# A change to a kernel

A Trainium2 kernel in Tile. Each change is traced through the code before it is run; then its result is given, and at the end why.

## The inputs

From the reference program:

~~~python
D_MODEL = 2048
BATCH = 1
SEQ = 512
DEPTH = 1
CHUNK = 64
Q_BLOCK = 128
HEAD_DIM = 128
N_HEADS = 4
BRANCH_W = N_HEADS * HEAD_DIM
N_BRANCH = 3
LEFT_CHUNKS = 8
BAND = (LEFT_CHUNKS + 1) * CHUNK
MAX_REL = 128
N_REL = 2 * MAX_REL + 1
QKVG_COLS = N_BRANCH * 4 * BRANCH_W
IN_COLS = QKVG_COLS + N_HEADS + N_BRANCH * D_MODEL
EPS = 1e-6
NEG = -1e30
kernel_name = "hybrid_fox_chunkrel_stickbreak_gated"
_drawn_inputs = setup_inputs
def setup_inputs(seed: int = 0) -> dict:
    key = jax.random.key(seed)
    ks = jax.random.split(key, 10)
    f32 = jnp.float32
    x = jax.random.normal(ks[0], (BATCH, SEQ, D_MODEL), f32)
    norm_g = 1.0 + 0.02 * jax.random.normal(ks[1], (DEPTH, D_MODEL), f32)
    w_in = jax.random.normal(ks[2], (DEPTH, D_MODEL, IN_COLS), f32) * D_MODEL ** -0.5
    b_f = 3.0 + 0.1 * jax.random.normal(ks[3], (DEPTH, N_HEADS), f32)
    b_gate = 0.02 * jax.random.normal(ks[4], (DEPTH, N_BRANCH * D_MODEL), f32)
    qk_norm_g = 1.0 + 0.02 * jax.random.normal(ks[5], (DEPTH, 4, HEAD_DIM), f32)
    rel_bias = 0.5 * jax.random.normal(ks[6], (DEPTH, N_HEADS, N_REL), f32)
    w_up = jax.random.normal(ks[7], (DEPTH, N_BRANCH, BRANCH_W, D_MODEL), f32) * BRANCH_W ** -0.5
    w_out = jax.random.normal(ks[8], (DEPTH, D_MODEL, D_MODEL), f32) * D_MODEL ** -0.5
    return {"x": x, "norm_g": norm_g, "w_in": w_in, "b_f": b_f, "b_gate": b_gate,
            "qk_norm_g": qk_norm_g, "rel_bias": rel_bias, "w_up": w_up, "w_out": w_out}
def setup_inputs(seed=0):
    import zlib
    import numpy as np
    out = dict(_drawn_inputs(seed))
    spreads = {}
    factors = {'norm_g': 7.098, 'b_f': 22.229, 'b_gate': 8.0, 'qk_norm_g': 8.0, 'rel_bias': 3.167}
    for name, (base, spread) in spreads.items():
        noise = np.random.default_rng([zlib.crc32(name.encode()), seed]).standard_normal(out[name].shape)
        drawn = base * np.exp(spread * noise) if base else spread * noise
        out[name] = __import__('jax').numpy.asarray(drawn.astype(out[name].dtype))
    for name, factor in factors.items():
        out[name] = (out[name] * factor).astype(out[name].dtype)
    return out
~~~

## The kernel

This version passes the check below. Parts that the changes do not touch are left out, as marked.

~~~python
import math
from contextlib import ExitStack
import concourse.bass as bass
import concourse.tile as tile
from concourse import mybir
from concourse._compat import with_exitstack
F32 = mybir.dt.float32
F32R = mybir.dt.float32r
BF16 = mybir.dt.bfloat16
AF = mybir.ActivationFunctionType
ALU = mybir.AluOpType
AX = mybir.AxisListType
P = 128
S = 512
D = 2048
HD = 128
NH = 4
W = 512
NB = 3
KT = D // P
QB = S // P
DT = D // P
UK = 8
CH = 4
NQ = 4
HS = S // 2
EPS = 1e-6
NEG = -1e30
WARM = 42
SCALE = HD ** -0.5
LA = 2
A, B, C = 0, 1, 2
Q, K, V, G = 0, 1, 2, 3
PE, ACT, DVE = 0, 1, 2
MARGIN = 0.25
class Event:
    def __init__(self, t=None):
        self.t = t
class Slots:
    def __init__(self, n, kept=0):
        self.free, self.kept = [0.0] * n, kept
class Task:
    def __init__(self, gen, slack, ready):
        self.gen, self.slack, self.ready = gen, slack, ready
        self.prev, self.fin = None, 0.0
        self.engine = self.cost = self.due = self.wait = None
class Flow:
    LATE = (0.3, 0.12, 0.12)
    def __init__(self):
        self.clock = [0.0] * 3
        self.idle = [0.0] * 3
        self.now = self.fin = 0.0
        self.tasks = []
    def set(self, event):
        event.t = self.fin
    def give(self, slots, n=1):
        slots.free += [self.fin] * n
    def spawn(self, gen, slack, ready=None):
        task = Task(gen, slack, self.now if ready is None else ready)
        self.tasks.append(task)
        self.advance(task)
    def advance(self, task):
        while True:
            self.ready = task.ready
            w = task.wait
            if w is None:
                w = next(task.gen, None)
                if w is None:
                    self.tasks.remove(task)
                    task.engine = None
                    return
            task.wait = w
            if isinstance(w, Event):
                if w.t is None:
                    return
                task.ready = max(task.ready, w.t)
            elif callable(w):
                if not w():
                    return
            elif isinstance(w[0], Slots):
                slots, n = w
                if len(slots.free) < n + (slots.kept if task.slack > 1 else 0):
                    return
                slots.free.sort()
                task.ready = max(task.ready, slots.free[n - 1])
                del slots.free[:n]
            else:
                task.engine, task.cost = w[:2]
                if task.engine != task.prev:
                    task.ready = max(task.ready, task.fin)
                    if task.engine == PE:
                        task.ready += MARGIN
                task.due = w[2] if len(w) > 2 else task.ready + task.slack
                return
            task.wait = None
    def run(self):
        while self.tasks:
            best = None
            for t in list(self.tasks):
                if t.engine is None:
                    self.advance(t)
            for t in self.tasks:
                if t.engine is not None:
                    key = (max(self.clock[t.engine], t.ready), t.due)
                    if best is None or key < best[0]:
                        best = key, t
            assert best is not None, [
                (t.gen.__qualname__.split(".")[-1], t.gen.gi_frame.f_lineno,
                 (len(t.wait[0].free), t.wait[1]) if isinstance(t.wait, tuple) else "event") for t in self.tasks]
            (start, _), t = best
            e = t.engine
            self.idle[e] += start - self.clock[e]
            self.now = start
            self.clock[e] = start + t.cost
            t.ready = self.clock[e]
            self.fin = t.fin = self.clock[e] + self.LATE[e]
            t.prev = e
            t.engine = t.wait = None
            self.advance(t)
def mm_us(n, x=1):
    return x * max(0.115, n / 2400 + 0.0133)
def act_us(n, x=1):
    return x * (0.075 + 0.00095 * n)
def dve_us(n, x=1):
    return x * (0.1 + 0.00105 * n)
@with_exitstack
def hybrid_kernel(
    ctx: ExitStack,
    tc: tile.TileContext,
    xT: bass.AP,
    xn: bass.AP,
    consts: bass.AP,
    w_col: bass.AP,
    b_gate: bass.AP,
    rel: bass.AP,
    w_up: bass.AP,
    w_out: bass.AP,
    out: bass.AP,
):
    nc = tc.nc
    PS = bass.MemoryType.PSUM
    cp = ctx.enter_context(tc.tile_pool(name="cp", bufs=1))
    xp = ctx.enter_context(tc.tile_pool(name="xp", bufs=NX))
    wp = ctx.enter_context(tc.tile_pool(name="wp", bufs=3))
    tp = ctx.enter_context(tc.tile_pool(name="tp", bufs=NT))
    sp = ctx.enter_context(tc.tile_pool(name="sp", bufs=8))
    dp = ctx.enter_context(tc.tile_pool(name="dp", bufs=1, space=bass.MemoryType.DRAM))
    pa = ctx.enter_context(tc.tile_pool(name="pa", bufs=4, space=PS))
    pt = ctx.enter_context(tc.tile_pool(name="pt", bufs=4, space=PS))
    uid = [0]
    def nm(s):
        uid[0] += 1
        return f"{s}_{uid[0]}"
    flow = Flow()
    spawn, set_, give = flow.spawn, flow.set, flow.give
    t2s, atts, raws, xps = Slots(NT, KEPT), Slots(4), Slots(NR), Slots(NX)
    accs = Slots(4)
    def t2(s, dt=F32):
        return tp.tile([P, S], dt, tag="t2", name=nm(s))
    def small(s):
        return sp.tile([P, 1], F32, tag="small", name=nm(s))
    def acc():
        return pa.tile([P, S], F32, tag="acc", name=nm("acc"))
    def att():
        return pt.tile([P, S], F32, tag="att", name=nm("att"))
    def f(ap):
        return ap.bitcast(F32)
    def blk(i):
        return slice(i * P, (i + 1) * P)
    LH, RH = slice(0, HS), slice(HS, S)
    def two(ap):
        return ap.rearrange("p (h s) -> p h s", h=2)
    class Parts:
        def __init__(self, s, ev=None):
            self.t = xp.tile([P, 2, 2, HS], F32R, tag="x", name=nm(s))
            self.hi, self.lo = self.t[:, :, 0, :], self.t[:, :, 1, :]
            self.ev = ev or [Event(), Event()]
        def half(self, i):
            return self.t[:, i, 0, :], self.t[:, i, 1, :], self.ev[i]
        def block(self, tb):
            t = self.t[:, tb // 2, :, (tb % 2) * P:(tb % 2 + 1) * P]
            return t[:, 0, :], t[:, 1, :]
    def pair_of(name, dt=F32R):
        return t2(name + "h", dt), t2(name + "l", dt)
    def split(hi, lo, src, n, ev=None, due=(), hi_ev=None):
        yield (ACT, act_us(n), *due)
        nc.scalar.activation(hi, src, AF.Copy)
        if hi_ev is not None:
            set_(hi_ev)
        yield (DVE, dve_us(n), *due)
        nc.vector.tensor_sub(lo, src, f(hi))
        if ev is not None:
            set_(ev)
    def minus(to, a, b):
        nc.vector.scalar_tensor_tensor(to, a, -1.0, b, op0=ALU.mult, op1=ALU.subtract)
    def mm3(ps, lh, ll, rh, rl, start, stop, more=False):
        nc.tensor.matmul(ps, lh, rh, start=start, stop=False, skip_group_check=more)
        nc.tensor.matmul(ps, lh, rl, start=False, stop=False, skip_group_check=more)
        nc.tensor.matmul(ps, ll, rh, start=False, stop=stop, skip_group_check=more)
    def mm(ps, w, x, start=False, stop=False, more=False):
        nc.tensor.matmul(ps, w, x, start=start, stop=stop, skip_group_check=more)
    line = [0.0, 0.0]
    def landing(ready, kb):
        line[0] = max(line[0], ready) + 0.5
        line[1] = max(line[1], line[0] + 1.0) + kb / 370.0
        return line[1] + 1.5
    def fetch(to, src, ready, kb):
        nc.sync.dma_start(to, src)
        return Event(landing(ready, kb))
    def add_up(to, src, ready, kb):
        nc.gpsimd.dma_start(to, src, accum_op=ALU.add)
        line[1] = max(line[1], ready + 1.0) + kb / 170.0
        return Event(line[1] + 2.5)
    def stored(slots, n, kb):
        slots.free += [landing(flow.fin, kb)] * n
    nc.scalar.preload_act_table_set("natural_log_exp_and_others")
    small_in = cp.tile([P, consts.shape[1]], F32, name="small_in")
    nc.scalar.dma_start(small_in, consts)
    gn = small_in[:, 0:KT]
    gqk = small_in[:, KT:KT + 4]
    bfc = small_in[:, KT + 4:KT + 5]
    wf = small_in[:, KT + 5:].rearrange("p (k h) -> p k h", h=NH)
    epsc = cp.tile([P, 1], F32, name="epsc")
    nc.gpsimd.memset(epsc, EPS)
    nhepsc = cp.tile([P, 1], F32, name="nhepsc")
    nc.gpsimd.memset(nhepsc, -0.5 * EPS)
    tmpc = t2("tmpc")
    onef, zerof, nu_f = tmpc[:, blk(0)], tmpc[:, blk(1)], tmpc[:, blk(2)]
    nc.gpsimd.memset(onef, 1.0)
    nc.gpsimd.memset(zerof, 0.0)
    identf = cp.tile([P, P], F32, name="identf")
    nc.gpsimd.affine_select(out=identf, in_=onef, pattern=[[1, P]], base=0, channel_multiplier=-1,
                            compare_op=ALU.is_equal, fill=0.0)
    identb = cp.tile([P, P], BF16, name="identb")
    nc.vector.tensor_copy(identb, identf)
    mska = cp.tile([P, P], BF16, name="mska")
    nc.gpsimd.affine_select(out=nu_f, in_=zerof, pattern=[[-1, P]], base=0, channel_multiplier=1,
                            compare_op=ALU.is_ge, fill=NEG)
    nc.vector.tensor_copy(mska, nu_f)
    mskc = cp.tile([P, P], F32, name="mskc")
    nc.gpsimd.affine_select(out=mskc, in_=zerof, pattern=[[-1, P]], base=0, channel_multiplier=1,
                            compare_op=ALU.is_gt, fill=NEG)
    gq = cp.tile([P, 4], F32, name="gq")
    nc.vector.tensor_copy(gq, gqk)
    for c in (0, 2):
        nc.vector.tensor_scalar_mul(gq[:, c:c + 1], gqk[:, c:c + 1], SCALE)
    junk = cp.tile([P, P], F32, name="junk")
    rstd = cp.tile([P, QB], F32, name="rstd")
    rstd_ev = Event()
    t2s.free = [0.0] * (NT - 1) + [8.0]
    ctx.enter_context(tc.manual_schedule(engines={mybir.EngineType.PE, mybir.EngineType.Activation,
                                                  mybir.EngineType.DVE}))
    units = []
    side = {}
    def at(u, g, slack=5.0):
        side.setdefault(u, []).append((g, slack))
    class Unit:
        def __init__(self, mms, after=None, shape=(2, S), srcs=()):
            self.shape, self.mms, self.after, self.srcs = list(shape), mms, after, srcs
            self.ready_hi, self.ready, self.there, self.raw = Event(), Event(), Event(), None
        def load(self):
            for s in self.srcs:
                yield raws, 1
                self.raw = raw_tile(self.shape)
                self.there.t = fetch(self.raw, s, flow.ready, 256 * self.shape[0]).t
        def split_done(self):
            give(raws)
    def raw_tile(shape=(2, S)):
        return wp.tile([P] + list(shape), F32, tag="raw", name=nm("raw"), bufs=NR)
    def prep(u):
        n = u.shape[0] * S
        u.hi = wp.tile([P] + u.shape, F32R, tag="wh", name=nm("wh"), bufs=LA + 1)
        u.lo = wp.tile([P] + u.shape, F32R, tag="wl", name=nm("wl"), bufs=LA + 1)
        yield u.there
        yield from split(u.hi, u.lo, u.raw, n, u.ready, hi_ev=u.ready_hi)
        u.split_done()
    def products(u, ps, kts, tbs, block, first=False, last=False, bank=None, done=None, outer=False):
        for group in [[tb] for tb in tbs] if outer else [tbs]:
            if bank is not None:
                for tb in group:
                    yield bank[0], 1
                    ps[tb] = bank[1]()
            for j, kt in enumerate(kts):
                for tb in group:
                    yield lambda: block(kt, tb) is not None
                    h, lo, ev = block(kt, tb)
                    yield ev
                    yield PE, mm_us(S, 2)
                    mm(ps[tb], h, u.hi[:, j, :], first and j == 0)
                    mm(ps[tb], lo, u.hi[:, j, :])
            yield u.ready
            for j, kt in enumerate(kts):
                for tb in group:
                    yield PE, mm_us(S)
                    mm(ps[tb], block(kt, tb)[0], u.lo[:, j, :], stop=last and j == len(kts) - 1)
            if last:
                for tb in group:
                    spawn(done(tb), 1.0, flow.fin)
    raw_hi = [Event() for _ in range(KT)]
    raw_ev = [Event() for _ in range(KT)]
    scaled, f_used = [Event() for _ in range(KT)], [Event() for _ in range(KT)]
    used_g = [Event() for _ in range(UK)]
    x1 = [Parts("x1", [raw_ev[k], Event()]) for k in range(UK)]
    x2 = [Parts("x2", [raw_ev[k + UK]] * 2) for k in range(UK)]
    xs = x1 + x2
    t23 = [None] * UK
    t4 = [None] * (UK // 2)
    xraw, x_in = [None] * KT, [Event() for _ in range(KT)]
    first_ps = att()
    atts.free.pop()
    nc.vector.memset(first_ps, 0.0)
    for _ in range(WARM):
        nc.tensor.matmul(first_ps[:, :P], identb, identb, start=True, stop=True)
    xps.free.clear()
    xnat = [xp.tile([P, 2, S], F32, tag="x", name=nm("xn")) for _ in range(UK)]
    give(xps, NX - 3 * UK)
    n_in = [Event() for _ in range(NQ * QB)]
    ssq = cp.tile([P, QB, NQ], F32, name="ssq")
    def prep_x(kt):
        due = (5.0 + 3.2 * kt,)
        yield x_in[kt]
        x = xraw[kt]
        if kt < 2:
            g = gn[:, kt:kt + 1]
            yield (ACT, act_us(S), *due)
            nc.scalar.activation(xs[kt].hi, two(x), AF.Copy, scale=g)
            set_(raw_hi[kt])
            yield (DVE, dve_us(S), *due)
            nc.vector.scalar_tensor_tensor(xs[kt].lo, two(x), g, f(xs[kt].hi), op0=ALU.mult, op1=ALU.subtract)
            set_(raw_ev[kt])
            yield (DVE, 0.5, due[0] + 5.0)
            nc.vector.tensor_scalar_mul(x, x, g)
            set_(scaled[kt])
            return
        if kt < 10:
            yield (DVE, 0.5, *due)
            nc.vector.tensor_scalar_mul(x, x, gn[:, kt:kt + 1])
        else:
            yield (ACT, 0.65, *due)
            nc.scalar.activation(x, x, AF.Copy, scale=gn[:, kt:kt + 1])
        set_(scaled[kt])
        yield from split(xs[kt].hi, xs[kt].lo, two(x), S, raw_ev[kt], due, raw_hi[kt])
    def rsqrt(y, ms, n, tmp, size):
        t, w, v = tmp
        yield ACT, act_us(size)
        nc.scalar.activation(t, ms, AF.Ln, bias=epsc, scale=1.0 / n)
        yield ACT, act_us(size)
        nc.scalar.activation(v, ms, AF.Identity, bias=nhepsc, scale=-0.5 / n)
        yield ACT, act_us(size)
        nc.scalar.activation(t, t, AF.Exp, scale=-0.5)
        yield ACT, act_us(size)
        nc.scalar.activation(w, t, AF.Square)
        yield DVE, dve_us(size)
        nc.vector.tensor_mul(w, w, v)
        yield DVE, dve_us(size)
        nc.vector.scalar_tensor_tensor(y, w, 1.5, t, op0=ALU.add, op1=ALU.mult)
    rd = dp.tile([QB, P], F32, name="rd")
    def norm_x():
        for i in range(NQ * QB):
            yield n_in[i]
            yield ACT, 0.75, 12.0 + 1.5 * i
            x = xnat[i // 2][:, i % 2, :]
            nc.scalar.activation(x, x, AF.Square, accum_out=ssq[:, i // NQ, i % NQ:i % NQ + 1])
        give(xps, UK)
        small_n = cp.tile([P, 4, QB], F32, name="small_n")
        m, tmp = small_n[:, 0, :], [small_n[:, i, :] for i in range(1, 4)]
        yield DVE, 0.2
        nc.vector.tensor_reduce(m, ssq, axis=AX.X, op=ALU.add)
        yield from rsqrt(rstd, m, D, tmp, QB)
        set_(rstd_ev)
        nc.sync.dma_start(rd.rearrange("b p -> p b"), rstd)
    def combos(k):
        due = (70.0 + 3 * k,)
        late = (80.0 + 3 * k,)
        for kt in (k, k + UK):
            yield raw_ev[kt]
            yield f_used[kt]
        a, b = xraw[k], xraw[k + UK]
        q = dve_us(HS)
        yield (DVE, q, *due)
        nc.vector.tensor_sub(a[:, LH], a[:, LH], a[:, RH])
        yield (DVE, q, *due)
        nc.vector.tensor_sub(a[:, RH], b[:, RH], a[:, RH])
        yield (DVE, q, *due)
        minus(b[:, RH], b[:, RH], a[:, LH])
        yield (DVE, q, *due)
        minus(b[:, LH], b[:, RH], b[:, LH])
        yield xps, 1
        t23[k] = Parts("t23")
        h, lo, ev = t23[k].half(0)
        yield from split(h, lo, b[:, RH], HS, ev, late)
        h, lo, ev = t23[k].half(1)
        yield from split(h, lo, a[:, RH], HS, ev, late)
        if k % 2 == 0:
            yield xps, 1
            t4[k // 2] = Parts("t4")
            set_(t4_ev[k // 2])
        yield t4_ev[k // 2]
        h, lo, ev = t4[k // 2].half(k % 2)
        yield from split(h, lo, b[:, LH], HS, ev, late)
        give(t2s)
        yield used_g[k]
        h, lo, ev = x1[k].half(1)
        yield from split(h, lo, a[:, LH], HS, ev, late)
        give(t2s)
    t4_ev = [Event() for _ in range(UK // 2)]
    def strassen_ops(x1, x2, t23, t4):
        def part(ts, i):
            def go(k, tb):
                t = ts[k]
                return t and (*t.block(2 * i + tb), t.ev[i])
            return go
        def quarter(k, tb):
            t = t4[k // 2]
            return t and (*t.block(2 * (k % 2) + tb), t.ev[k % 2])
        return {1: part(x1, 0), 2: part(x2, 0), 3: part(x2, 1), 5: part(x1, 1), 6: part(t23, 0), 7: part(t23, 1),
                4: quarter}
    class Product(Unit):
        def __init__(self, task, p, c):
            super().__init__(task.mms_of(p, c))
            self.task, self.p, self.c = task, p, c
        def load(self):
            task, p, c = self.task, self.p, self.c
            if p in (3, 6):
                return
            yield raws, 1
            self.raw = raw_tile()
            first, more = {1: ((0, 0), None), 2: ((0, 1), None), 4: ((1, 1), None),
                           5: ((1, 1), (1, 0)), 7: ((0, 0), (1, 0))}[p]
            ev = fetch(self.raw, task.src(*first, c), flow.ready, 512)
            if more is not None:
                ev = add_up(self.raw, task.src(*more, c), ev.t, 512)
            self.there.t = ev.t
            if p == 5:
                for q in (6, 3):
                    task.unit(q, c).raw = self.raw
        def split_done(self):
            if self.p in (3, 4, 7):
                give(raws)
            elif self.p in (1, 2):
                spawn(self.sum_up(), 4.0)
        def sum_up(self):
            task, c = self.task, self.c
            own, after = (5, 6) if self.p == 1 else (6, 3)
            to = task.unit(own, c)
            yield to.ready
            yield DVE, dve_us(2 * S)
            nc.vector.tensor_add(to.raw, to.raw, self.raw)
            give(raws)
            set_(task.unit(after, c).there)
    PLAIN = [(p, c) for p in (5, 1, 6, 7, 4, 2, 3) for c in range(CH)]
    class Strassen:
        def __init__(self, src, ops, done, order=PLAIN, other=(), rest=None):
            self.src, self.ops, self.done, self.rest = src, ops, done, rest
            self.order, self.other = order, other
            self.ps, self.ev = {}, {}
            self.v, self.u, self.u2, self.u3 = ([None, None] for _ in range(4))
            self.units = [Product(self, p, c) for p, c in order]
        def unit(self, p, c):
            return self.units[self.order.index((p, c))]
        def event(self, *key):
            return self.ev.setdefault(key, Event())
        def mms_of(self, p, c):
            own = [x for q, x in self.order if q == p]
            first, last = c == own[0], c == own[-1]
            slots, new = (atts, att) if p in self.other else (accs, acc)
            def go(u):
                ps = self.ps.setdefault(p, [None, None])
                if first:
                    yield slots, 2
                    ps[:] = new(), new()
                yield from products(u, ps, (2 * c, 2 * c + 1), (0, 1), self.ops[p], first, last,
                                    done=lambda tb: self.after(p, tb, slots), outer=last)
            return go
        def left(self, name, tb, op):
            if self.rest is None:
                set_(self.event(name, tb))
                return
            yield t2s, 1
            r = t2("xr")
            yield fetch(r, self.rest(name, tb), flow.now, 256)
            yield DVE, dve_us(S)
            op(r)
            give(t2s)
            set_(self.event(name, tb))
        def after(self, p, tb, slots):
            ps = self.ps[p][tb]
            v, u, u2, u3 = self.v, self.u, self.u2, self.u3
            add, sub = nc.vector.tensor_add, nc.vector.tensor_sub
            d = DVE, dve_us(S)
            def finished(name, c):
                spawn(self.done(name, tb, c), 1.0, flow.fin)
            if p in (1, 5):
                yield t2s, 1
                c = t2("v" if p == 5 else "u")
                yield ACT, act_us(S)
                nc.scalar.activation(c, ps, AF.Copy)
                (v if p == 5 else u)[tb] = c
                give(slots)
                set_(self.event(p, tb))
            elif p == 6:
                yield self.event(1, tb)
                yield t2s, 1
                u2[tb] = t2("s")
                yield d
                add(u2[tb], u[tb], ps)
                give(slots)
                set_(self.event(6, tb))
                spawn(self.left("c11", tb, lambda r: add(u[tb], u[tb], r)), 4.0, flow.fin)
            elif p == 7:
                yield self.event(6, tb)
                yield t2s, 1
                u3[tb] = t2("w")
                yield d
                add(u3[tb], u2[tb], ps)
                give(slots)
                yield self.event(5, tb)
                yield d
                add(u2[tb], u2[tb], v[tb])
                spawn(self.left("c12", tb, lambda r: add(u2[tb], u2[tb], r)), 4.0, flow.fin)
                yield d
                minus(v[tb], u3[tb], v[tb])
                spawn(self.left("c21", tb, lambda r: sub(u3[tb], r, u3[tb])), 4.0, flow.fin)
                spawn(self.left("c22", tb, lambda r: add(v[tb], v[tb], r)), 4.0, flow.fin)
                yield self.event("c22", tb)
                finished("c22", v[tb])
            elif p == 4:
                yield self.event("c21", tb)
                yield d
                (minus if self.rest is None else sub)(u3[tb], u3[tb], ps)
                give(slots)
                finished("c21", u3[tb])
            elif p == 2:
                yield self.event("c11", tb)
                yield d
                add(u[tb], u[tb], ps)
                give(slots)
                finished("c11", u[tb])
            else:
                yield self.event("c12", tb)
                yield d
                add(u2[tb], u2[tb], ps)
                give(slots)
                finished("c12", u2[tb])
# ... lines 545 to 547 left out
    fd, fd2 = dp.tile([4, NH, S], F32, name="fd"), dp.tile([NH, S], F32, name="fd2")
    def forget_bias():
        T = S // 32
        lf = cp.tile([P, 5 * T], F32, name="lf")
# ... lines 552 to 585 left out
    def tri(name, dt=F32):
        t = [t2(name, dt) for _ in range(3)]
        return [t[0], t[1][:, :S - P], t[2][:, :S - 2 * P], t[1][:, S - P:]]
    heads = []
    class Head:
        def __init__(self, n, h, last=False):
            self.n, self.h, self.last = n, h, last
            self.prev = heads[-1] if heads else None
            heads.append(self)
            self.hl = [None] * QB
            self.c, self.t, self.ev, self.count = [None] * QB, {}, {}, {}
        def event(self, *key):
            return self.ev.setdefault(key, Event())
        def nth(self, key, n):
            self.count[key] = self.count.get(key, 0) + 1
            return self.count[key] == n
        def got(self, tb, c, src):
            yield rstd_ev
            yield ACT, act_us(S)
            nc.scalar.activation(c, src, AF.Copy, scale=rstd[:, tb:tb + 1])
            self.c[tb] = c
            set_(self.event("c", tb))
        def all_there(self):
            for tb in range(QB):
                yield self.event("c", tb)
        def taken(self):
            if self.nth("taken", 4):
                give(t2s, QB)
        def norms(self):
            yield from self.all_there()
            t = sp.tile([P, 5, 2 * QB], F32, tag="norms", name=nm("norms"), bufs=2)
# ... lines 617 to 623 left out
            for r in (K, Q):
                for tb in range(QB):
                    i = r * QB + tb
                    yield ACT, 0.25
                    c = self.c[tb][:, blk(r)]
                    nc.scalar.activation(c, c, AF.Copy, scale=y[:, i:i + 1])
                set_(self.event("n", r))
        def turned(self, r):
            yield PE, 0.11 * QB
            ps = att()
            for tb in range(QB):
                nc.tensor.transpose(ps[:, blk(tb)], self.c[tb][:, blk(r)], identf)
            self.taken()
            return ps
        def qk(self, r):
# ... lines 639 to 647 left out
            if self.n == C:
                yield from split(h, lo, ps, S)
            else:
                i = 2 * self.n + r
                g = gq[:, i:i + 1]
                yield ACT, act_us(S)
                nc.scalar.activation(h, ps, AF.Copy, scale=g)
                yield DVE, dve_us(S)
                nc.vector.scalar_tensor_tensor(lo, ps, g, f(h), op0=ALU.mult, op1=ALU.subtract)
            give(atts)
            set_(self.event("p", r))
        def values(self):
# ... lines 660 to 663 left out
            for tb in range(QB):
                c = self.c[tb][:, blk(V)]
                yield ACT, act_us(P)
                nc.scalar.activation(h[:, blk(tb)], c, AF.Copy)
                yield DVE, dve_us(P)
                nc.vector.tensor_sub(lo[:, blk(tb)], c, f(h[:, blk(tb)]))
            self.taken()
            set_(self.event("v"))
        def gate(self):
            yield from self.all_there()
            yield t2s, 1
            yield atts, 1
            ps = yield from self.turned(G)
            yield ACT, act_us(S)
            self.t[G] = t2("g")
            nc.scalar.activation(self.t[G], ps, AF.Copy)
            give(atts)
            set_(self.event(G))
        def parts_of(self, j):
            if j < 3:
                yield t2s, 2
                h, lo = pair_of("a")
                self.hl[j] = [t[:, :S - j * P] for t in (h, lo)]
                if j == 1:
                    self.hl[3] = [t[:, S - P:] for t in (h, lo)]
                set_(self.event("hl", j))
            else:
                yield self.event("hl", 1)
        def soft_start(self):
# ... lines 693 to 695 left out
            if n == A:
# ... lines 697 to 699 left out
                yield ev
                yield DVE, dve_us(2 * S)
                nc.vector.tensor_tensor_scan(b, b, b, 0.0, op0=ALU.add, op1=ALU.max)
                set_(self.event("b"))
# ... lines 704 to 711 left out
        def soft_scores(self, i):
# ... lines 713 to 725 left out
            done = self.nth("s", QB)
            yield DVE, dve_us(m) + 0.15
            b = self.bias[:, :m] if n == A else self.bias[:, S - m:]
            nc.vector.tensor_tensor_reduce(out=p, in0=ps, in1=b, scale=1.0, scalar=-3e38, op0=ALU.add, op1=ALU.max,
                                           accum_out=mx)
            nc.vector.tensor_scalar_mul(mx, mx, -1.0)
            give(atts)
            yield ACT, act_us(m) + 0.25
            nc.scalar.activation(p, p, AF.Exp, bias=mx, accum_out=sm)
            if done:
                give(t2s, 5)
            yield DVE, 0.16
            nc.vector.reciprocal(sm, sm)
            yield ACT, act_us(m) + 0.1
            nc.scalar.activation(p, p, AF.Copy, scale=sm)
            set_(self.event("s", i))
        def soft_trans(self, j):
# ... lines 743 to 752 left out
            if self.nth("t", QB):
                give(t2s, 3)
            yield from split(*self.hl[j], ps[:, j * P:], S - j * P, self.event("a", j))
            give(atts)
        def turn(self):
            if self.prev is not None:
                yield self.prev.event("o", QB - 1)
        def stick_start(self):
            yield from self.turn()
            yield t2s, 3
            self.p = tri("p")[::-1]
            set_(self.event("room"))
        def stick_scores(self, i):
# ... lines 766 to 775 left out
            z = self.p[i]
            yield ACT, act_us(m)
            nc.scalar.activation(z, ps, AF.Copy, scale=SCALE)
            give(atts)
            yield DVE, dve_us(P)
            nc.vector.tensor_add(z[:, blk(i)], z[:, blk(i)], mskc)
            yield t2s, 1
            t = t2("lk")[:, :m]
            yield DVE, dve_us(m)
            nc.vector.scalar_tensor_tensor(t, z, -1.0, z, op0=ALU.mult, op1=ALU.min)
            yield ACT, act_us(m)
            nc.scalar.activation(t, t, AF.Exp)
            yield ACT, act_us(m)
            nc.scalar.activation(t, t, AF.Ln, bias=1.0)
            yield DVE, dve_us(m)
            nc.vector.scalar_tensor_tensor(t, z, 0.0, t, op0=ALU.max, op1=ALU.add)
            yield DVE, dve_us(2 * m)
            back = t[:, ::-1]
            nc.vector.tensor_tensor_scan(back, back, back, 0.0, op0=ALU.add, op1=ALU.max)
            yield DVE, dve_us(m)
            nc.vector.tensor_sub(z, z, t)
            give(t2s)
            yield ACT, act_us(m)
            nc.scalar.activation(z, z, AF.Exp)
            set_(self.event("s", i))
        def silu(self):
# ... lines 802 to 804 left out
            y = self.y = t2("y")
            a, v = (ACT, act_us(S)), (DVE, dve_us(S))
            yield a
            nc.scalar.activation(y, g, AF.Abs)
# ... lines 809 to 820 left out
        def av(self, j):
# ... lines 822 to 839 left out
            yield self.event("g")
            yield DVE, dve_us(S)
            nc.vector.tensor_mul(self.y, self.y, self.o)
            give(atts)
            set_(self.event("y"))
            if not self.last:
                yd[self.n, self.h] = dp.tile([P, S], F32, name=nm("yd"))
# ... lines 847 to 863 left out
    def group(n, h):
        return n * NH + h
    def gate_group(i):
        return NB * NH + i
    def brow(i):
        yield t2s, 1
        b = brows[i] = t2("bg")
        brow_ev[i].t = fetch(b, b_gate[i:i + 1, :].to_broadcast([P, S]), flow.now, 256).t
    brows, brow_ev, brow_used = {}, {i: Event() for i in range(NB * NQ)}, {}
    def spill(i, tb, c, src):
        yield brow_ev[i]
        yield rstd_ev
        yield DVE, dve_us(S)
        nc.vector.scalar_tensor_tensor(c, src, rstd[:, tb:tb + 1], brows[i], op0=ALU.mult, op1=ALU.add)
        brow_used[i] = brow_used.get(i, 0) + 1
        if brow_used[i] == QB:
            give(t2s)
        key = (i // NQ, i % NQ, tb)
        gl[key] = dp.tile([P, S], F32, name=nm("gl"))
        nc.sync.dma_start(gl[key], c)
        stored(t2s, 1, 256)
    def quad(parts, g, done, early=False):
        ps = [None] * QB
        tbs = range(QB)
        def block(kt, tb):
            h, lo = xs[kt].block(tb)
            return h, lo, raw_ev[kt]
        def mms(kts):
            def go(u):
                first, last = kts[0] == 0, kts[-1] == KT - 1
                if not early or last:
                    bank = (accs, acc) if first else None
                    yield from products(u, ps, kts, tbs, block, first, last, bank, done=lambda tb: done(tb, ps[tb]),
                                        outer=first or last)
                    if not early:
                        for kt in kts:
                            if kt < UK:
                                set_(used_g[kt])
                else:
                    if first:
                        yield accs, QB
                        ps[:] = [acc() for _ in tbs]
                    for part in range(3):
                        if part == 2:
                            yield u.ready
                        for j, kt in enumerate(kts):
                            yield (raw_hi[kt], raw_ev[kt], raw_ev[kt])[part]
                            yield PE, mm_us(S, QB)
                            w = u.lo if part == 2 else u.hi
                            for tb in tbs:
                                mm(ps[tb], block(kt, tb)[part == 1], w[:, j, :], kt + part == 0)
                if early and (kts[-1] + 1) % 4 == 0:
                    four = range(kts[-1] - 3, kts[-1] + 1)
                    for kt in four:
                        yield scaled[kt]
                    yield PE, 0.97
                    for j, kt in enumerate(four):
                        nc.tensor.matmul(first_ps[32 * j:32 * j + NH, :], wf[:, kt, :], xraw[kt],
                                         start=kt < 4, stop=kt >= KT - 4, tile_position=(0, 32 * j))
                    for kt in four:
                        set_(f_used[kt])
            return go
        def src(kts):
            w = w_col[g, kts[0] // 2]
            return w if len(kts) == 2 else w[:, kts[0] % 2:kts[0] % 2 + 1, :]
        return [Unit(mms(k), shape=(len(k), S), srcs=[src(k)]) for k in parts]
    def take_f():
        yield t2s, 1
        yield ACT, act_us(S)
        v = t2("f")
        nc.scalar.activation(v, first_ps, AF.Copy)
        give(atts)
        for j in range(4):
            nc.sync.dma_start(fd[j], v[32 * j:32 * j + NH, :])
        stored(t2s, 1, 16)
        f_ev.t = flow.fin + 3.0
    def first_head():
        hd = Head(C, 0)
        def done(tb, ps):
            yield t2s, 1
            yield from hd.got(tb, t2("c"), ps)
            give(accs)
        units.extend(quad([[0], [1]] + [[k, k + 1] for k in range(2, KT, 2)], group(C, 0), done, True))
        units[-1].after = take_f
        u0 = len(units)
        at(u0 - 2, lambda: brow(0))
        def gates_done(tb, ps):
            yield t2s, 1
            c = t2("c")
            yield from spill(0, tb, c, ps)
            give(accs)
        units.extend(quad([[k, k + 1] for k in range(0, KT, 2)], gate_group(0), gates_done))
        at(u0 + OFF["fb"], forget_bias)
# ... lines 957 to 962 left out
        def done(name, tb, c):
            if name in ("c11", "c12"):
                return spill(i, tb + 2 * (name == "c12"), c, c)
            return hd.got(tb + 2 * (name == "c22"), c, c)
        def src(m, half, c):
            return w_col[groups[m], CH * half + c]
# ... lines 969 to 979 left out
    def freed(slots, n, event=None):
        def go():
            slots.free += [flow.fin] * n
            if event is not None:
                set_(event)
            return
            yield
        return go
    for u, n in ((end - 20, UK), (end - 12, UK), (end - 8, UK // 2), (end, UK)):
        at(u, freed(xps, n))
    def split_y(i):
        def go():
# ... lines 992 to 997 left out
            else:
                yield t2s, 1
                t = t2("yr")
                yield fetch(t, yd[n, h], flow.now, 256)
            yield from split(ys[i].hi, ys[i].lo, two(t), S, y_ev[i])
            give(t2s)
        return go
    for i in range(NB * NH - 1):
        at(end - 17 + i, split_y(i))
    at(end + 1, split_y(NB * NH - 1))
    sig, sig_ev = {}, {}
    def gates_of(n, g, tb):
        yield last_head.event("hl", 2)
        yield t2s, 1
        t = sig[n, g, tb] = t2("sg")
        yield fetch(t, gl[n, g, tb], flow.now, 256)
        yield last_head.event("g")
        yield ACT, act_us(S) + 0.1
        nc.scalar.activation(t, t, AF.Sigmoid)
        set_(sig_ev[n, g, tb])
    merged, merged_ev = {}, {}
    def up_units(g, b):
        n = (C, B, A)[b]
        ps = [None] * QB
        for tb in range(QB):
            sig_ev[n, g, tb] = Event()
            merged_ev[b, g, tb] = Event()
        def taken(tb):
            yield sig_ev[n, g, tb]
            t = sig[n, g, tb]
            yield DVE, dve_us(S)
            nc.vector.tensor_mul(t, ps[tb], t)
            give(accs)
            if b == 0:
                merged[g, tb] = t
            else:
                yield merged_ev[b - 1, g, tb]
                yield DVE, dve_us(S)
                nc.vector.tensor_add(merged[g, tb], merged[g, tb], t)
                give(t2s)
            set_(merged_ev[b, g, tb])
        def mms(i):
            def block(k, tb):
                y = b * NH + 2 * i + k
                return ys[y] and (*ys[y].block(tb), y_ev[y])
            def go(u):
                yield from products(u, ps, (0, 1), range(QB), block, i == 0, i == 1, None if i else (accs, acc),
                                    done=taken, outer=True)
            return go
        return [Unit(mms(i), srcs=[w_up[g, b, i]]) for i in range(2)]
    m1, m2, m23, m4 = [None] * UK, [None] * UK, [None] * UK, [None] * (UK // 2)
    m4_ev = [Event() for _ in range(UK // 2)]
    kept_m, m1_ev, mus = {}, [Event() for _ in range(UK)], {}
    def turned_m(g, i):
        for tb in range(QB):
            yield merged_ev[NB - 1, g, tb]
        yield atts, 1
        yield PE, 0.11 * QB
        ps = att()
        for tb in range(QB):
            nc.tensor.transpose(ps[:, blk(tb)], merged[g, tb][:, blk(i)], identf)
        turns[g] = turns.get(g, 0) + 1
        if turns[g] == QB:
            give(t2s, QB)
        yield t2s, 1
        yield ACT, act_us(S)
        m = t2("m")
        nc.scalar.activation(m, ps, AF.Copy)
        give(atts)
        k = 4 * g + i
        if k < UK:
            kept_m[k] = m
            spawn(merged_a(k, m), 4.0, flow.fin)
        else:
            spawn(merged_b(k - UK, m), 3.0, flow.fin)
    turns = {}
    def merged_a(k, a):
        yield DVE, dve_us(HS)
        nc.vector.tensor_sub(a[:, RH], a[:, LH], a[:, RH])
        yield xps, 1
        m1[k] = Parts("m1", [m1_ev[k]] * 2)
        yield from split(m1[k].hi, m1[k].lo, two(a), S, m1_ev[k])
    def merged_b(k, b):
        a = kept_m[k]
        yield m1_ev[k]
        yield t2s, 1
        t = t2("mt")
        if k % 2 == 0:
            yield t2s, 1
            mus[k // 2] = t2("mu")
        u = mus[k // 2][:, RH if k % 2 else LH]
        q = DVE, dve_us(HS)
        yield q
        minus(t[:, LH], b[:, RH], a[:, RH])
        yield q
        minus(t[:, RH], t[:, LH], a[:, LH])
        give(t2s)
        yield q
        minus(u, t[:, LH], b[:, LH])
        yield xps, 1
        ev = Event()
        m23[k] = Parts("m23", [ev, ev])
        yield from split(m23[k].hi, m23[k].lo, two(t), S, ev)
        give(t2s)
        if k % 2 == 0:
            yield xps, 1
            m4[k // 2] = Parts("m4")
            set_(m4_ev[k // 2])
        yield xps, 1
        ev = Event()
        m2[k] = Parts("m2", [ev, ev])
        yield from split(m2[k].hi, m2[k].lo, two(b), S, ev)
        give(t2s)
        yield m4_ev[k // 2]
        h, lo, ev = m4[k // 2].half(k % 2)
        yield from split(h, lo, u, HS, ev)
        if k % 2:
            give(t2s)
    for g in (0, 2, 1, 3):
        for b in range(NB):
            for tb in range(QB):
                at(len(units) - 3 + tb // 2, lambda n=(C, B, A)[b], g=g, tb=tb: gates_of(n, g, tb))
            units.extend(up_units(g, b))
        for i in range(QB):
            at(len(units) - 1, lambda g=g, i=i: turned_m(g, i))
    for b in range(NB):
        at(len(units) - 2 * (NB - 1 - b), freed(xps, NH))
    mops = strassen_ops(m1, m2, m23, m4)
    def out_task(i):
        where = dict(c11=(0, 0), c12=(2, 0), c21=(0, 1), c22=(2, 1))
        def place(name, tb):
            b, q = where[name]
            return b + tb, 2 * i + q
        def done(name, tb, c):
            yield ACT, 0.05
            nc.scalar.dma_start(out[place(name, tb)[0], place(name, tb)[1]], c)
            stored(t2s, 1, 256)
        def rest(name, tb):
            return xn[place(name, tb)[0], place(name, tb)[1]]
        def src(m, half, c):
            return w_out[2 * i + m, CH * half + c]
        order, other = PLAIN, ()
        if i == 0:
            order = [(p, c) for cs in ((0, 1), (2, 3)) for p in (5, 1, 6) for c in cs]
            order += PLAIN[3 * CH:]
            other = (6,)
        return Strassen(src, mops, done, order, other, rest).units
    for i in range(2):
        units.extend(out_task(i))
    def loads():
        def x(kt):
            yield t2s, 1
            xraw[kt] = t2("x")
            x_in[kt].t = fetch(xraw[kt], xT[kt], 0.0, 256).t
        def n(i):
            n_in[i].t = fetch(xnat[i // 2][:, i % 2, :], xn[i // NQ, i % NQ], 0.0, 256).t
        order = [("x", 0), ("w", 0), ("x", 1), ("w", 1), ("x", 2), ("x", 3), ("w", 2)] + [("n", i) for i in range(4)]
        order += [("x", 4), ("x", 5), ("w", 3)] + [("n", i) for i in range(4, 8)]
        order += [("x", 6), ("x", 7), ("w", 4)] + [("n", i) for i in range(8, 12)]
        order += [("x", 8), ("x", 9), ("w", 5)] + [("n", i) for i in range(12, 16)]
        for i in range(6, 9):
            order += [("x", 2 * i - 2), ("x", 2 * i - 1), ("w", i)]
        for kind, i in order:
            if kind == "x":
                yield from x(i)
            elif kind == "n":
                n(i)
            else:
                yield from units[i].load()
        for u in units[9:]:
            yield from u.load()
    def stream():
        for i, u in enumerate(units):
            for g, slack in side.pop(i, ()):
                spawn(g(), slack, flow.fin)
            for j in range(LA + 1) if i == 0 else (i + LA,):
                if j < len(units):
                    spawn(prep(units[j]), 2.5, flow.fin)
            yield u.ready_hi
            yield from u.mms(u)
            if u.after is not None:
                spawn(u.after(), 0.0, flow.fin)
    line[0] = 0.8
    flow.fin = 5.0
    spawn(loads(), 0.0, 0.0)
    for kt in range(KT):
        spawn(prep_x(kt), 5.0)
    spawn(norm_x(), 5.0)
    for k in range(UK):
        spawn(combos(k), 5.0)
    spawn(stream(), 1e9)
    flow.run()
    assert not side, side
NT = 20
KEPT = 1
NX = 28
NR = 7
OFF = dict(cs=4, ct=12, co=14, s=8, t=14, o=16, s1=3, t1=4, o1=5, fb=8)
_OUT = (QB, NQ, P, S)
def kernel(**inputs):
    import numpy as np
    import concourse.bacc as bacc
    from concourse.bass_utils import run_bass_kernel_spmd
    g = {k: np.ascontiguousarray(v) for k, v in inputs.items()}
    w = g["w_in"][0]
    nq = NB * 4 * W
    def chunks(a, rows):
        return a.reshape(rows // (2 * P), 2, P, -1, S).transpose(3, 0, 2, 1, 4)
    heads = w[:, :nq].reshape(D, NB, 4, NH, HD).transpose(0, 1, 3, 2, 4).reshape(D, nq)
    w_col = chunks(np.concatenate([heads, w[:, nq + NH:]], axis=1), D)
    bf = np.repeat(g["b_f"][0], P // NH).reshape(P, 1)
    consts = [g["norm_g"][0].reshape(KT, P).T, g["qk_norm_g"][0].T, bf,
              w[:, nq:nq + NH].reshape(KT, P, NH).transpose(1, 0, 2).reshape(P, KT * NH)]
    rel = g["rel_bias"][0]
    at = np.clip(np.arange(P)[:, None] + S - P - np.arange(S)[None, :], -128, 128) + 128
    arrays = {
        "xT": g["x"][0].T.reshape(DT, P, S),
        "xn": g["x"][0].reshape(QB, P, DT // NQ, S).transpose(0, 2, 1, 3),
        "consts": np.concatenate(consts, axis=1),
        "w_col": w_col,
        "b_gate": g["b_gate"][0].reshape(NB * NQ, S),
        "rel": rel[:, at],
        "w_up": np.stack([chunks(u, W) for u in g["w_up"][0][::-1]], axis=1),
        "w_out": chunks(g["w_out"][0], D),
    }
    arrays = {k: np.ascontiguousarray(v) for k, v in arrays.items()}
    nc = bacc.Bacc("TRN2", target_bir_lowering=False, num_devices=1)
    args = [nc.dram_tensor(f"in_{k}", v.shape, mybir.dt.from_np(v.dtype), kind="ExternalInput").ap()
            for k, v in arrays.items()]
    args.append(nc.dram_tensor("out_0", _OUT, F32, kind="ExternalOutput").ap())
    with tile.TileContext(nc, schedule_with_timeline_sim=True) as tc:
        hybrid_kernel(tc, *args)
    r = run_bass_kernel_spmd(nc, [{f"in_{k}": v for k, v in arrays.items()}], core_ids=[0])
    o = np.asarray(r.results[0]["out_0"])
    return np.ascontiguousarray(o.transpose(0, 2, 1, 3).reshape(1, S, D))
~~~

## The check

Each version is built for the chip and then run in the instruction-level simulator with its race detector on. The run must end, and the outputs must be finite and agree with the reference within bounds. A version can fail by a data race, a semaphore race, a deadlock, NaN or inf, wrong values, a read of memory that it has not written, or a refusal by the build. The simulator fills memory that was never written with NaN and refuses most reads of bytes that still belong to an earlier tile. Tile gives a tile its slot at its first write; tiles of one tag take their slots in the order in which the code first writes them, while other ready work may be reordered; a deadlock over slots is found when the kernel is built. The race detector takes semaphore waits and drains, with what follows from them, as order. Queue order serves between TensorE's matmuls and transposes, except in the row-tile case below; on another engine it does not order a compute instruction's write after an earlier compute instruction's read, whatever the distance. It also counts as data races, when nothing orders them, two engines on one PSUM bank and 32-partition quadrant, reads included; two matmuls from different row tiles of one tiling mode into one bank and quadrant; and two Pool instructions in which different Q7 cores both read or both write the same 16 partitions, the cores being counted from each operand's start partition. A wait on an engine's compute instruction covers its earlier compute instructions. Most reads of SBUF or PSUM bytes last written under another tensor's name are refused, padding included.

## Change 1, to the kernel above

~~~diff
--- before.py
+++ after.py
@@ -154,7 +154,7 @@
     flow = Flow()
     spawn, set_, give = flow.spawn, flow.set, flow.give
     t2s, atts, raws, xps = Slots(NT, KEPT), Slots(4), Slots(NR), Slots(NX)
-    accs = Slots(4)
+    accs, wls = Slots(4), Slots(LA)
     def t2(s, dt=F32):
         return tp.tile([P, S], dt, tag="t2", name=nm(s))
     def small(s):
@@ -270,9 +270,15 @@
     def prep(u):
         n = u.shape[0] * S
         u.hi = wp.tile([P] + u.shape, F32R, tag="wh", name=nm("wh"), bufs=LA + 1)
-        u.lo = wp.tile([P] + u.shape, F32R, tag="wl", name=nm("wl"), bufs=LA + 1)
         yield u.there
-        yield from split(u.hi, u.lo, u.raw, n, u.ready, hi_ev=u.ready_hi)
+        yield ACT, act_us(n)
+        nc.scalar.activation(u.hi, u.raw, AF.Copy)
+        set_(u.ready_hi)
+        yield wls, 1
+        u.lo = wp.tile([P] + u.shape, F32R, tag="wl", name=nm("wl"), bufs=LA)
+        yield DVE, dve_us(n)
+        nc.vector.tensor_sub(u.lo, u.raw, f(u.hi))
+        set_(u.ready)
         u.split_done()
     def products(u, ps, kts, tbs, block, first=False, last=False, bank=None, done=None, outer=False):
         for group in [[tb] for tb in tbs] if outer else [tbs]:
@@ -1175,6 +1181,7 @@
                     spawn(prep(units[j]), 2.5, flow.fin)
             yield u.ready_hi
             yield from u.mms(u)
+            give(wls)
             if u.after is not None:
                 spawn(u.after(), 0.0, flow.fin)
     line[0] = 0.8
@@ -1191,7 +1198,7 @@
 NT = 20
 KEPT = 1
 NX = 28
-NR = 7
+NR = 8
 OFF = dict(cs=4, ct=12, co=14, s=8, t=14, o=16, s1=3, t1=4, o1=5, fb=8)
 _OUT = (QB, NQ, P, S)
 def kernel(**inputs):
~~~

### Trace

1. The diff, in order.
 - `accs, wls = Slots(4), Slots(LA)`: a scheduler counter of 2 for tag "wl".
 - `prep`: `split` is written out inline. `yield wls, 1` stands between the ACT copy and the DVE subtraction, and `u.lo` is allocated after it with `bufs=LA` (2 slots, was 3). Tag "wh" keeps 3.
 - `stream`: `give(wls)` after `yield from u.mms(u)`.
 - `NR = 7` becomes 8: tag "raw" gets 8 buffers, and `raws` counts 8.

2. Space. A "wl" slot is 2 x 512 x 4 = 4096 bytes per partition, and a "raw" slot is [P, 2, 512] F32, also 4096. One is removed and one added in pool `wp`. Units of shape [1, S] do not change the slot maximum. The total is unchanged.

3. The inlined split. The old body was ACT copy, `set_(hi_ev)`, DVE `tensor_sub(lo, src, f(hi))`, `set_(ev)`. The new one has the same operands: `u.raw` F32 and `f(u.hi)` F32 in SBUF, `u.lo` F32R in SBUF. `due` was empty before, and both yields still give two-element tuples. Values do not change. `yield wls, 1` has a `Slots` in place 0, so `advance` takes the slot branch.

4. Is `u.lo` read before it exists? `products` reads `u.lo[:, j, :]` only after `yield u.ready`. The early branch of `quad` has `if part == 2: yield u.ready` and then `w = u.lo if part == 2 else u.hi`, so parts 0 and 1 do not touch the attribute. `set_(u.ready)` follows the subtraction. Each read finds written bytes under its own name.

5. Are takes and gives balanced? `stream` spawns one `prep` per unit: j = 0, 1, 2 at i = 0, then i + 2. It gives one slot after each unit. Unit 0 gives the slot that unit 2 needs, unit 1 that of unit 3, and the last unit's give has no taker. All three kinds of `mms` (products, Strassen `go`, early quad) issue all `u.lo` matmuls before returning; `spawn(done(tb), ...)` reads only PSUM. Part of `stages` is left out, but all units pass through this one loop.

6. Can the third "wl" tile be first written before a reader of the first is in the code? Unit 2's subtraction follows `yield wls, 1`, which finds nothing until `give(wls)` runs after unit 0's last matmul was emitted. So the release waited on covers only earlier instructions, and Tile puts the wait of DVE on TensorE. The WAR is closed with a semaphore rather than queue order. A middle trip: unit 40 streaming holds one slot and 41 the other; 42 has hi only, in the third "wh" slot, and gets lo after 40. The last unit finds its predecessor's predecessor released.

7. Can units i+1 and i+2 hold both slots while i, now streaming, has none? That would stop the flow: i waits for `ready`, and only the end of i gives. At the start preps 0, 1, 2 wait on `there`. `loads` fetches w0, w1, w2 in that order, so their times rise; the hi copies are picked by (start, due), and unit 0 is earliest. On its hi copy `advance` takes a slot at once. Unit 1 takes the second, and unit 2 waits.

8. Steady state for ordinary loads: when i-1 ends, `give(wls)` runs, and then `prep(i+2)` is spawned at the next loop head. A new prep must first wait for its ACT turn before it can ask for a slot. A prep already waiting stands earlier in `tasks` and is advanced first in `run`. So i+1, if it waits, precedes i+2, and i was served a trip earlier. Even where i+2 overtakes i+1, i holds its own and finishes, and its give serves i+1.

9. Units with a late `there`: p = 6 and p = 3, set by `sum_up`. For PLAIN, (6, c) comes four units after (1, c), and (3, c) four after (2, c). `out_task(0)` is closer: 5a 5b 1a 1b 6a 6b 5c 5d. Here 1b's lo waits until 5b ends, is written while 1a streams, and then `sum_up` needs `(5,b).ready`, set long before. `prep(6b)` is spawned at the start of 1b, `prep(5c)` at the start of 6a. For a stop at 6b, 5c and 5d would both have to hold slots before 6b's hi copy. `prep(5d)` is spawned only at the start of 6b, one whole unit after 6a started and two after 1b's subtraction became possible. 1b cannot be finished before 1b's lo exists, and `sum_up` is then one DVE pass with slack 4. The stop would need that pass delayed for all of 6a and the start of 6b; the picker orders equal starts by due, so this closes for the printed orders. The order used in `stages` is partly left out and is not guessed.

10. Raw buffers, which are now held longer because `split_done` follows the lo slot. Can `raws` run dry with no give? In a Strassen task the four p = 5 raws stay until (3, c). Beyond those, 8 - 4 = 4 serve p = 1, 7, 4, 2. A unit not yet streamed holds its raw only until `wls` comes, and the streaming units supply that. If `loads` is stopped at unit m, all earlier units have their raws and can stream; their splits free raws in turn. Next-task p = 5 loads come after (2, 3), and the remaining p = 3 units need no raw. `sum_up` of p = 1 or 2 waits only for earlier units' `ready`. No cycle results.

11. The first loads mix x and w: x(2j-2), x(2j-1) precede w(j). A stop on `raws` at w8 leaves all x tiles fetched. Units 0 to 5 need x only up to index 9, so they go on and give raws. With 8 raw buffers w7 no longer has to wait. The `yield scaled[kt]` waits concern x tiles, not "wl".

12. Does the eighth raw break the accounting? `give(raws)` for p = 7 or 4 follows the new subtraction. For p = 1 or 2 it follows `tensor_add(to.raw, to.raw, self.raw)`, after `yield to.ready`, so the last reader of the old value of `to.raw` has been emitted. Tag "raw" has `bufs=NR` and the counter `Slots(NR)`, both 8. DMA writers wait on the release through Tile.

13. Neighbours on the engines. ACT can now emit more between hi and lo, while DVE may delay lo by a unit. Every consumer waits on `ready`, so this costs time only. PSUM use and `accs` are untouched; a different pick order could change how `t2s` are shared, with `assert best is not None` as the guard. No new cycle between a `t2s` holder and a "wl" slot was found in what is printed: holders are emptied by ACT/DVE work, or wait for later units, whose `wls` supply is coupled to `t2s` as before, through blocks and through `accs`.

14. Forecast: no race, no unwritten read and no growth in space was found. The riskiest access is the DVE write of `u.lo` into a slot that unit i-2's matmuls read; Tile's wait on the release closes it, and `give(wls)` after `yield from u.mms(u)` paired with `yield wls, 1` keeps that wait on earlier instructions. What remains is a stop of the list scheduler from changed timing in partly hidden orders. A pass is expected.

Verdict before the run: it passes the check (chance of passing: 85 in 100).

### Result

The version passed the check.

## Why change 1 passed

A near version deadlocked:

~~~text
DeadlockException: Deadlock detected!
Tile raw_1754_9127 (needed by I-9128, InstDMACopy from kernel.py::208) is waiting for a slot of tag 'raw' of pool 'wp' (bufs=8); all of that tag's slots are held by raw_1701_8876, raw_1707_8903, raw_1708_8915, raw_1720_8974, raw_1724_8992, raw_1725_9001, raw_1735_9035, raw_1746_9088.
Tile wl_1750_9104 (needed by I-9126, InstTensorTensor from kernel.py::191) is waiting for a slot of tag 'wl' of pool 'wp' (bufs=2); all of that tag's slots are held by wl_1723_8990, wl_1727_9013.
If the tiles on a line above must be live at the same time, raise bufs= for their tag or give some of them another tag.
[cut]
~~~

From that version to this one:

~~~diff
--- before.py
+++ after.py
@@ -155,5 +155,5 @@
     spawn, set_, give = flow.spawn, flow.set, flow.give
     t2s, atts, raws, xps = Slots(NT, KEPT), Slots(4), Slots(NR), Slots(NX)
-    accs = Slots(4)
+    accs, wls = Slots(4), Slots(LA)
     def t2(s, dt=F32):
         return tp.tile([P, S], dt, tag="t2", name=nm(s))
@@ -271,7 +271,13 @@
         n = u.shape[0] * S
         u.hi = wp.tile([P] + u.shape, F32R, tag="wh", name=nm("wh"), bufs=LA + 1)
+        yield u.there
+        yield ACT, act_us(n)
+        nc.scalar.activation(u.hi, u.raw, AF.Copy)
+        set_(u.ready_hi)
+        yield wls, 1
         u.lo = wp.tile([P] + u.shape, F32R, tag="wl", name=nm("wl"), bufs=LA)
-        yield u.there
-        yield from split(u.hi, u.lo, u.raw, n, u.ready, hi_ev=u.ready_hi)
+        yield DVE, dve_us(n)
+        nc.vector.tensor_sub(u.lo, u.raw, f(u.hi))
+        set_(u.ready)
         u.split_done()
     def products(u, ps, kts, tbs, block, first=False, last=False, bank=None, done=None, outer=False):
@@ -1176,4 +1182,5 @@
             yield u.ready_hi
             yield from u.mms(u)
+            give(wls)
             if u.after is not None:
                 spawn(u.after(), 0.0, flow.fin)
~~~

The danger is emission order. `manual_schedule` covers PE, ACT and DVE. If `prep` emits the subtraction that first writes a third "wl" tile before the last `u.lo` matmul of an older unit, the DVE instruction waits for a release that comes later in the program. Every DVE instruction behind it waits as well. Those matmuls can need that DVE work, so a cycle is possible.

The near version already had `bufs=LA`, but `split` there asked for no "wl" slot. Its message fits: wl_1750_9104, needed by I-9126 (InstTensorTensor, the `tensor_sub`), waits while wl_1723_8990 and wl_1727_9013 hold both slots. The "raw" line, I-9128 with all 8 slots held, is likely linked, since a raw tile stays held at least until its subtraction has read it. The rest of the cycle is cut from the message; the PE link is likely, not printed.

Here `Slots(LA)` counts 2, equal to `bufs=LA`. `yield wls, 1` stands before the tile and its subtraction, and `give(wls)` runs only after `yield from u.mms(u)` has emitted all readers. The slot wait therefore points only at earlier instructions. The ACT copy stays ahead of the request, so `ready_hi` and the hi matmuls that come before `yield u.ready` do not wait for a "wl" slot. The deciding rule comes from the code and the message: a counted slot must be given back after its last reader is emitted.

On a chip. No chip run of this version is shown, and a pass in the simulator leaves that open.

The trace in hindsight. Step 6 decided it: the release "covers only earlier instructions". Steps 7 and 8 rightly asked whether the two slots could be taken past the streaming unit.

Step 5 is false in "reads only PSUM": `spill` also reads `brows[i]` and `rstd`, and `after` reads SBUF tiles such as `u[tb]`. None of them reads `u.lo`, so the count of gives stands.

Step 9 is false in "two after 1b's subtraction became possible": that is the end of 5b, and 1a, 1b and 6a lie before the start of 6b, so three units. The margin is larger than stated.

Step 10 is false in "holds its raw only until `wls` comes": a p = 1 or 2 unit gives its raw only after the `tensor_add` in `sum_up`, as step 12 says, and a p = 5 raw stays until (3, c). Those later waits are for `ready` of earlier units or for later units that load no raw of their own, so the conclusion stands.

Step 9 set aside the partly left-out `stages`, and step 13 left scheduler timing open. The pass settles both for this build: neither the assert in `run` nor Tile's slot search stopped it.

To carry over. When a tag loses a buffer under a hand-made emission order, check that a counter of the same size is taken before each tile's first write and given back only after its last reader is emitted, and that the unit being streamed always gets its slot.
